# A change to a kernel

A Trainium2 kernel in Tile. Each change is traced through the code before it is run; then its result is given, and at the end why.

## The inputs

From the reference program:

~~~python
D_MODEL = 1024
BATCH = 1
SEQ = 1024
DEPTH = 2
N_MIXERS = 2
N_MLA_LAYERS = (DEPTH + 1) // 2
N_DIL_LAYERS = DEPTH // 2
MLA_HEADS = 16
MLA_NOPE = 64
MLA_ROPE = 32
MLA_QK = MLA_NOPE + MLA_ROPE
MLA_V = 64
Q_LORA = 3 * D_MODEL // 8
KV_LORA = D_MODEL // 4
MLA_IN = Q_LORA + KV_LORA + MLA_ROPE
ROPE_THETA = 10000.0
Q_BLOCK = 128
DIL_GROUPS = ((128, 1), (512, 4), (2048, 16))
N_DIL_GROUPS = len(DIL_GROUPS)
DIL_HEADS = 16
DIL_HEAD_DIM = 64
DIL_IN = N_DIL_GROUPS * 3 * DIL_HEADS * DIL_HEAD_DIM
N_BUCKETS = 32
MAX_DISTANCE = 1024
D_FF = 4 * D_MODEL
N_MOD = 6
EPS = 1e-6
kernel_name = "hybrid_mla_dilated_encoder"
_drawn_inputs = setup_inputs
def setup_inputs(seed: int = 0) -> dict:
    key = jax.random.key(seed)
    ks = jax.random.split(key, 24)
    f32 = jnp.float32
    nrm = lambda k, shape, s: jax.random.normal(k, shape, f32) * s
    gain = lambda k, shape: 1.0 + 0.05 * jax.random.normal(k, shape, f32)
    D = D_MODEL
    return {
        "x": nrm(ks[0], (BATCH, SEQ, D), 1.0),
        "c": nrm(ks[1], (BATCH, D), 1.0),
        "positions": jnp.broadcast_to(jnp.arange(SEQ, dtype=jnp.int32), (BATCH, SEQ)),
        "ada_w": nrm(ks[2], (DEPTH, D, N_MOD * D), 0.5 * D ** -0.5),
        "ada_b": nrm(ks[3], (DEPTH, N_MOD * D), 0.02),
        "norm_mix": gain(ks[4], (DEPTH, D)),
        "norm_mlp": gain(ks[5], (DEPTH, D)),
        "mlp_w1": nrm(ks[6], (DEPTH, D, D_FF), D ** -0.5),
        "mlp_w2": nrm(ks[7], (DEPTH, D_FF, D), D_FF ** -0.5),
        "mla_w_in": nrm(ks[8], (N_MLA_LAYERS, D, MLA_IN), D ** -0.5),
        "mla_g_qa": gain(ks[9], (N_MLA_LAYERS, Q_LORA)),
        "mla_w_qb": nrm(ks[10], (N_MLA_LAYERS, Q_LORA, MLA_HEADS * MLA_QK), Q_LORA ** -0.5),
        "mla_g_kva": gain(ks[11], (N_MLA_LAYERS, KV_LORA)),
        "mla_w_kvb": nrm(ks[12], (N_MLA_LAYERS, KV_LORA, MLA_HEADS * (MLA_NOPE + MLA_V)), KV_LORA ** -0.5),
        "mla_g_q": gain(ks[13], (N_MLA_LAYERS, MLA_QK)),
        "mla_g_k": gain(ks[14], (N_MLA_LAYERS, MLA_QK)),
        "mla_w_o": nrm(ks[15], (N_MLA_LAYERS, MLA_HEADS * MLA_V, D), (MLA_HEADS * MLA_V) ** -0.5),
        "dil_w_in": nrm(ks[16], (N_DIL_LAYERS, D, DIL_IN), D ** -0.5),
        "dil_g_q": gain(ks[17], (N_DIL_LAYERS, N_DIL_GROUPS, DIL_HEAD_DIM)),
        "dil_g_k": gain(ks[18], (N_DIL_LAYERS, N_DIL_GROUPS, DIL_HEAD_DIM)),
        "dil_w_o": nrm(ks[19], (N_DIL_LAYERS, DIL_HEADS * DIL_HEAD_DIM, D), (DIL_HEADS * DIL_HEAD_DIM) ** -0.5),
        "rel_bias": nrm(ks[20], (N_BUCKETS, N_DIL_GROUPS * DIL_HEADS), 0.3),
    }
def setup_inputs(seed=0):
    import zlib
    import numpy as np
    out = dict(_drawn_inputs(seed))
    spreads = {}
    factors = {'norm_mix': 8.0,
     'mla_g_qa': 8.0,
     'mla_w_qb': 2.748,
     'mla_g_kva': 8.0,
     'mla_g_q': 8.0,
     'mla_g_k': 8.0,
     'dil_g_q': 8.0,
     'dil_g_k': 8.0,
     'rel_bias': 5.849}
    for name, (base, spread) in spreads.items():
        noise = np.random.default_rng([zlib.crc32(name.encode()), seed]).standard_normal(out[name].shape)
        drawn = base * np.exp(spread * noise) if base else spread * noise
        out[name] = jnp.asarray(drawn.astype(out[name].dtype))
    for name, factor in factors.items():
        out[name] = (out[name] * factor).astype(out[name].dtype)
    return out
~~~

## The kernel

This version passes the check below. Parts that the changes do not touch are left out, as marked.

~~~python
import math
from contextlib import ExitStack
from fractions import Fraction
import concourse.bass as bass
import concourse.tile as tile
from concourse import mybir
from concourse.masks import make_identity
F32 = mybir.dt.float32
F32R = mybir.dt.float32r
F16 = mybir.dt.float16
BF16 = mybir.dt.bfloat16
I32 = mybir.dt.int32
# ... lines 13 to 15 left out
PSUM = bass.MemoryType.PSUM
DRAM = bass.MemoryType.DRAM
P = 128
D = 1024
S = 1024
NT = 8
ND = 8
EPS = 1e-6
H = 16
# ... lines 25 to 32 left out
TURN = "0.15915494309189533576888376337251436203445964574045644874766734405889679763422653509011380276625308595607"
# ... lines 34 to 55 stand in the diff
        self.n += 1
        return f"{s}_{self.n}"
    def G(self, name, shape=(P, 1024), dt=F32R):
        return self.gp.tile(list(shape), dt, tag="g", name=self.nm(name))
    def T(self, name, shape=(P, 512), dt=F32, tag="t2"):
        return self.tp.tile(list(shape), dt, tag=tag, name=self.nm(name))
    def sm(self, name, n, dt=F32, bufs=6):
        return self.sp.tile([P, n], dt, tag=f"s{n}", bufs=bufs, name=self.nm(name))
    def C(self, name, shape, dt=F32):
        return self.cp.tile(list(shape), dt, tag=name, name=name)
    def M(self, name, shape, dt=F32):
        return self.mp.tile(list(shape), dt, tag=name, name=name)
    def setup(self):
        nc, a = self.nc, self.a
        nc.scalar.preload_act_table_set("natural_log_exp_and_others")
        self.ident = self.C("ident", [P, P])
# ... lines 72 to 77 stand in the diff
        nc = self.nc
# ... lines 79 to 82 left out
        nc.scalar.activation(l, ms, AF.Ln, bias=self.eps)
# ... lines 84 to 89 left out
    def split(self, hi, lo, src, lo_eng=None):
        nc = self.nc
        nc.scalar.activation(hi, src, AF.Copy)
        (lo_eng or nc.vector).tensor_tensor(lo, src, hi.bitcast(F32), op=ALU.subtract)
    def consts(self, psp):
# ... lines 95 to 102 left out
        ps = psp.tile([P, 512], F32, tag="b1", name=self.nm("psc"))
        nc.tensor.transpose(ps[:, 0:128], rows, self.ident)
        nc.tensor.transpose(ps[:, 128:133], rows2[0:5, :], self.ident[0:5, 0:5])
        self.colc = self.C("colc", [P, 136])
# ... lines 107 to 111 left out
        nc.vector.tensor_scalar(e, e, 1.0, None, op0=ALU.add)
# ... lines 113 to 155 stand in the diff
        ms = self.sm("xms", 4)
        for i in range(4):
            junk = self.G("xj", dt=F32)
            nc.scalar.activation(junk, xs[half * 4 + i], AF.Square, scale=1.0 / 32.0, accum_out=ms[:, i : i + 1])
        r = self.rstd(ms, 4, "xr")
        out = []
        for i in range(4):
            g = self.G("xh", dt=F32)
# ... lines 164 to 182 stand in the diff
        mm(out, lh, rl, start=False, stop=False)
        mm(out, ll, rh, start=False, stop=last)
    def load(self, src, shape, name, dt=F32, alloc=None):
        g = (alloc or self.G)(name, shape, dt)
        self.nc.sync.dma_start(out=g, in_=src)
        return g
    def wsplit(self, src, shape, name, row=None, gain=None, alloc=None):
        nc = self.nc
        raw = self.load(src, shape, name + "r")
        hi, lo = ((alloc or self.G)(name + k, shape) for k in "hl")
        if row is not None:
            nc.gpsimd.tensor_tensor(raw, raw, row, op=ALU.mult)
        if gain is not None:
            nc.scalar.activation(hi, raw, AF.Copy, scale=gain)
            nc.vector.scalar_tensor_tensor(lo, raw, gain, hi.bitcast(F32), op0=ALU.mult, op1=ALU.subtract)
        else:
            self.split(hi, lo, raw)
        return hi, lo
# ... lines 201 to 203 left out
        pos = self.M("posc", [P, 8], I32)
# ... lines 205 to 214 left out
        ang, a1, a2, acc, pr, t, it = mk("ang"), mk("a1", F32R), mk("a2"), mk("acc"), mk("pr"), mk("itf"), mk("it", I32)
        tt(v3(ang), posf.unsqueeze(2).broadcast_to([P, 8, 16]), inv.unsqueeze(1).broadcast_to([P, 8, 16]), op=ALU.mult)
# ... lines 217 to 255 left out
    def rope(self, eng, out, x, t, n, name):
# ... lines 257 to 264 left out
        u = self.mp.tile([P, n, 16], F32, tag="rp", bufs=3, name=self.nm(name + "u2"))
        w = self.mp.tile([P, n, 16], F32, tag="rp", bufs=3, name=self.nm(name + "w2"))
# ... lines 267 to 286 stand in the diff
                    nc.scalar.activation(junk[:, 0:384], ps[:, 0, 0:384], AF.Square, scale=QL ** -0.5,
# ... lines 288 to 296 left out
                for c in range(5):
                    pt = psp.tile([P, 512], F32, tag="b1", name=self.nm("pslt"))
                    for i in range(4):
                        nc.tensor.transpose(pt[:, i * P : (i + 1) * P], lats[i][:, c * P : (c + 1) * P], self.ident)
                    sl = slice(half * 512, half * 512 + 512)
                    self.split(latT[0][c][:, sl], latT[1][c][:, sl], pt)
# ... lines 303 to 309 stand in the diff
        gk = self.M("gk", [P, QK])
        nc.sync.dma_start(out=gq, in_=a["mla_g_q"].broadcast_to([P, QK]))
# ... lines 312 to 319 left out
        with tc.tile_pool(name="psB", bufs=2, space=PSUM, reuse_waits="tile") as psp:
# ... lines 321 to 371 left out
        OT, OTs, heads = [], [], {}
        with tc.tile_pool(name="psC", bufs=2, space=PSUM, reuse_waits="tile") as psp:
# ... lines 374 to 410 left out
                    u["ps"] = psp.tile([P, 1024], F32, tag="s", name=self.nm("pss"))
# ... lines 412 to 417 left out
                    nc.vector.tensor_reduce(m, u["ps"], op=ALU.min, axis=AX.X)
# ... lines 419 to 437 left out
                    avs[h] = psp.tile([P, 2, 256], F32, tag="av", bufs=1, name=self.nm("pav"))
# ... lines 439 to 461 left out
            for n in range(N + 13):
# ... lines 463 to 468 left out
                    transp(us[(n - 5) // 4], (n - 5) % 4)
# ... lines 470 to 478 stand in the diff
            for p0, n, src in xsrc(t):
                nc.sync.dma_start(out=x[p0 : p0 + n, :], in_=src)
# ... lines 481 to 486 stand in the diff
                    ks = slice(b * 512, (b + 1) * 512)
                    for d in range(ND):
                        self.mm3(ps[:, ks], OTs[d][0][:, ts], OTs[d][1][:, ts], wo[d][0][:, ks], wo[d][1][:, ks],
                                 d == 0, d == ND - 1)
                y = self.G("y", dt=F32)
# ... lines 492 to 498 stand in the diff
            def up(c):
                w1 = [self.wsplit(a["mlp_w1"][l, g * 512 : (g + 1) * 512, c * 256 : (c + 1) * 256]
                                  .rearrange("(d p) f -> p d f", p=P), (P, 4, 256), "w1") for g in range(2)]
                us = [[self.X(f"u{k}") for k in range(2)] for _ in range(2)]
                for half in range(2):
                    for f in range(2):
                        ps = psp.tile([P, 512], F32, tag="u", bufs=3, name=self.nm("psu"))
                        fs = slice(f * P, (f + 1) * P)
# ... lines 507 to 513 stand in the diff
                        nc.vector.tensor_tensor(r, r, r, op=ALU.mult)
                        hs = slice(half * 512, (half + 1) * 512)
                        self.split(us[f][0][:, hs], us[f][1][:, hs], r)
                return us
            def down(c, us):
                w2 = [self.wsplit(a["mlp_w2"][l, (2 * c + f) * P : (2 * c + f + 1) * P, :], (P, 1024), "w2", row=gate)
                      for f in range(2)]
                for t in range(NT):
                    ts = slice(t * P, (t + 1) * P)
                    ps = psp.tile([P, 1024], F32, tag="y", name=self.nm("psy"))
                    for b in range(2):
                        ks = slice(b * 512, (b + 1) * 512)
                        for f in range(2):
                            self.mm3(ps[:, ks], us[f][0][:, ts], us[f][1][:, ts], w2[f][0][:, ks], w2[f][1][:, ks],
                                     f == 0, f == 1)
# ... lines 529 to 576 stand in the diff
            else:
                segs = [(1, 64, 0, 63), (65, 63, 1, 0)]
                nc.vector.memset(dl, 0)
# ... lines 580 to 612 stand in the diff
                    PAD = 256
                    pk = g1.tile([P, PAD + S + 512], I32, name=f"pk{g}", tag="pk")
# ... lines 615 to 626 left out
                    for t in range(NT):
# ... lines 628 to 630 left out
                        elif g == 1:
                            tok = lambda j: t // 2 + 4 * ((t % 2) * P - 64 + j)
                            q0 = t // 2 + 4 * (t % 2) * P
                            pq = pos[:, q0 : q0 + 4 * 127 + 1 : 4].unsqueeze(1)
                        else:
# ... lines 636 to 642 stand in the diff
                                nc.vector.tensor_tensor(
                                    dl.rearrange("p k (r l) -> p k r l", r=2),
                                    key.unsqueeze(2).unsqueeze(3).broadcast_to([P, 8, 2, 64]),
                                    pq.broadcast_to([P, 8, 2, 64]), op=ALU.subtract)
# ... lines 647 to 656 stand in the diff
                                    nc.tensor.matmul(ps[:, kb].rearrange("p h q -> p (h q)"), X[:, kb, :], Dm[k],
                                                     start=k == 0, stop=k == 2)
                            bt = gp.tile([P, H, 8, 4], F32, name=self.nm("gb"), tag="gb")
# ... lines 660 to 666 stand in the diff
            return [(0, P, dram[t * P : (t + 1) * P, :])]
        if g == 1:
# ... lines 669 to 680 stand in the diff
        mkp = lambda name, bufs: ctx.enter_context(tc.tile_pool(name=name, bufs=bufs, reuse_waits="tile"))
        dpool = mkp("dil", 2)
        psp = ctx.enter_context(tc.tile_pool(name="psD", bufs=8, space=PSUM, reuse_waits="tile"))
        D_ = lambda name, shape, dt, bufs: dpool.tile(list(shape), dt, tag=name, bufs=bufs, name=self.nm(name))
        PS = lambda name, dt=F32: psp.tile([P, 512], dt, tag="b", name=self.nm(name))
# ... lines 686 to 698 left out
        def weights(c0s, name):
            out = []
            for half in range(2):
                raw = self.G(name + "r", (P, 4, 256), F32)
                o = 0
                for c0, n in c0s:
                    nc.sync.dma_start(out=raw[:, :, o : o + n],
                                      in_=w_in[half * 512 : (half + 1) * 512, c0 : c0 + n].rearrange("(d p) f -> p d f", p=P))
                    o += n
                hi, lo = self.G(name + "h", (P, 4, 256)), self.G(name + "l", (P, 4, 256))
                self.split(hi, lo, raw)
                out.append((hi, lo))
# ... lines 711 to 723 stand in the diff
            r4 = r.rearrange("p (i e) -> p i e", e=64)
            nc.scalar.activation(v4[:, :, 0:64], p4, AF.Copy)
# ... lines 726 to 728 left out
            if g == 2:
                for i in range(2):
# ... lines 731 to 740 stand in the diff
                nc.sync.dma_start(out=VS[t][64:128], in_=vst[0:64, i])
# ... lines 742 to 752 stand in the diff
            nc.scalar.activation(sq, ps, AF.Square, scale=0.125)
            nc.vector.tensor_reduce(ms, sq.rearrange("p (n e) -> p n e", e=64), op=ALU.add, axis=AX.X)
# ... lines 755 to 790 left out
        def scores(u, t):
# ... lines 792 to 798 stand in the diff
            w0 = min(max(P * t - 64, 0), S - 256)
# ... lines 800 to 805 left out
            lo, hi = span(g, t)
# ... lines 807 to 822 left out
        def ptrans(u, t, p):
            blocks = [(64, 0)] if u["g"] == 2 else [(0, 0), (128, 1)]
            ps = PS("pspt")
            n = len(blocks)
            for e in range(2):
                for c, b in blocks:
                    nc.tensor.transpose(ps[:, (n * e + b) * P : (n * e + b + 1) * P], p[:, e, c : c + P], self.ident)
            pT = D_("pT", (P, 2, 4 * P), F16, 2)
            nc.scalar.activation(pT[:, 0, 0 : 2 * n * P], ps[:, 0 : 2 * n * P], AF.Copy)
            nc.vector.tensor_tensor(pT[:, 1, 0 : 2 * n * P], ps[:, 0 : 2 * n * P], pT[:, 0, 0 : 2 * n * P], op=ALU.subtract)
            return pT
# ... lines 834 to 844 left out
            nc.vector.tensor_reduce(u["U"][:, t, :].rearrange("p (e d) -> p e d", e=2),
                                    ps[:, 0:384].rearrange("p (e k d) -> p e d k", e=2, k=3), op=ALU.add, axis=AX.X)
            if t == 7:
                finish(u)
        OTs = []
        merged = {}
        def finish(u):
# ... lines 852 to 908 left out
            hi, lo = self.G("oTh"), self.G("oTl")
# ... lines 910 to 915 left out
            if pr < 6:
                for k, x in enumerate((hi, lo)):
                    nc.sync.dma_start(out=oTd[pr, k], in_=x.bitcast(F32))
                OTs.append(None)
            else:
# ... lines 921 to 971 stand in the diff
# ... lines 972 to 974 left out
def program(tc, a):
    nc = tc.nc
# ... lines 977 to 1023 stand in the diff
# ... lines 1024 to 1027 left out
def shape_constants():
# ... lines 1029 to 1031 left out
    for i in range(32):
        if i < 16:
            lo, hi = -(th[i + 1] - 1), -th[i]
# ... lines 1035 to 1059 left out
~~~

## The check

Each version is built for the chip and then run in the instruction-level simulator with its race detector on. The run must end, and the outputs must be finite and agree with the reference within bounds. A version can fail by a data race, a semaphore race, a deadlock, NaN or inf, wrong values, a read of memory that it has not written, or a refusal by the build. The simulator fills memory that was never written with NaN and refuses most reads of bytes that still belong to an earlier tile. Tile gives a tile its slot at its first write; tiles of one tag take their slots in the order in which the code first writes them, while other ready work may be reordered; a deadlock over slots is found when the kernel is built.

## Change 1, to the kernel above

~~~diff
--- before.py
+++ after.py
@@ -34,22 +34,22 @@
 SIN = [6.283185307179272, -41.34170223990397, 81.60524914911338, -76.70584755192637, 42.058135154406145,
        -15.081487582176214, 3.6658800799569424]
 class K:
-    def __init__(self, ctx, tc, a, ng=31):
+    def __init__(self, ctx, tc, a, ng=30):
         self.ctx, self.tc, self.nc, self.a = ctx, tc, tc.nc, a
         nc = tc.nc
         self.cp = ctx.enter_context(tc.tile_pool(name="const", bufs=1))
         self.gp = ctx.enter_context(tc.tile_pool(name="gran", bufs=ng))
-        self.tp = ctx.enter_context(tc.tile_pool(name="tmp", bufs=3))
+        self.tp = ctx.enter_context(tc.tile_pool(name="tmp", bufs=4))
         self.sp = ctx.enter_context(tc.tile_pool(name="small", bufs=4))
         self.dp = ctx.enter_context(tc.tile_pool(name="scratch", bufs=1, space=DRAM))
         self.n = 0
         self.ax = None
-    def aux(self, n=16):
-        self.ax = self.tc.tile_pool(name=self.nm("aux"), bufs=n, reuse_waits="tile")
-        self.ap = self.ax.__enter__()
+    def aux(self, n=15):
+        self.ax = ExitStack()
+        self.ap = self.ax.enter_context(self.tc.tile_pool(name=self.nm("aux"), bufs=n, reuse_waits="tile"))
+        self.dap = self.ax.enter_context(self.tc.tile_pool(name=self.nm("ada"), bufs=3, reuse_waits="tile"))
     def aux_end(self):
-        self.ax.__exit__(None, None, None)
-        self.ax = None
+        self.ax.close()
     def X(self, name, shape=(P, 1024), dt=F32R):
         return self.ap.tile(list(shape), dt, tag="x", name=self.nm(name))
     def nm(self, s):
@@ -72,6 +72,8 @@
         make_identity(nc, self.ident)
         self.ones = self.C("ones", [P, P])
         nc.vector.memset(self.ones, 1.0)
+        self.mods = {}
+        self.gates = self.dp.tile([4, 1024], F32, name="gates")
         self.eps = self.C("eps", [P, 1])
         nc.vector.memset(self.eps, EPS)
     def rstd(self, ms, n, name):
@@ -113,43 +115,40 @@
         nc.vector.reciprocal(e, e)
         self.cond = self.C("cond", [P, 8])
         nc.vector.tensor_tensor(self.cond, cc, e, op=ALU.mult)
-    def ada_acc(self, l, s):
+    def ada_half(self, l, s, half, psp, tag):
         nc = self.nc
         w = self.a["ada_w"][l].rearrange("(p j) n -> p j n", j=8)
-        acc = self.G("adacc", dt=F32)
+        acc = self.dap.tile([P, 512], F32, tag="acc", bufs=2, name=self.nm("adacc"))
+        c0 = s * 1024 + half * 512
         for j in range(8):
-            g = self.G("adaw", dt=F32)
-            nc.sync.dma_start(out=g, in_=w[:, j, s * 1024 : (s + 1) * 1024])
+            g = self.dap.tile([P, 512], F32, tag="w", bufs=3, name=self.nm("adaw"))
+            nc.sync.dma_start(out=g, in_=w[:, j, c0 : c0 + 512])
             if j == 0:
                 nc.vector.tensor_scalar(acc, g, self.cond[:, 0:1], None, op0=ALU.mult)
             else:
                 nc.vector.scalar_tensor_tensor(acc, g, self.cond[:, j : j + 1], acc, op0=ALU.mult, op1=ALU.add)
-        return acc
-    def ada_col(self, l, s, psp):
-        nc = self.nc
-        acc = self.ada_acc(l, s)
-        ps = psp.tile([P, 512], F32, tag="b1", name=self.nm("psac"))
-        for d in range(ND):
+        ps = psp.tile([P, 512], F32, tag=tag, bufs=1 if tag == "m" else None, name=self.nm("psac"))
+        if s % 3 == 2:
+            row = self.T("grow")[0:1, :]
+            nc.sync.dma_start(out=row, in_=self.a["ada_b"][l : l + 1, c0 : c0 + 512])
+            nc.tensor.matmul(ps[0:1, :], self.ones[:, 0:1], acc, start=True, stop=True)
+            nc.vector.tensor_tensor(row, ps[0:1, :], row, op=ALU.add)
+            nc.sync.dma_start(out=self.gates[l * 2 + s // 3 : l * 2 + s // 3 + 1, half * 512 : half * 512 + 512], in_=row)
+            return
+        m = self.mods.setdefault((l, s), None)
+        if m is None:
+            m = self.mods[(l, s)] = self.C(f"mod{l}{s}", [P, 8])
+        for d in range(4):
             nc.tensor.matmul(ps[:, d : d + 1], acc[:, d * P : (d + 1) * P], self.ones[:, 0:1], start=True, stop=True)
-        m = self.C(f"mod{l}{s}", [P, 8])
-        nc.vector.tensor_tensor(m, ps[:, 0:8], self.colc[:, l * 48 + s * 8 : l * 48 + s * 8 + 8], op=ALU.add)
-        return m
-    def ada_mod(self, l, s, psp, gcol):
-        nc = self.nc
-        sc = self.ada_col(l, s + 1, psp)
-        sh = self.ada_col(l, s, psp)
-        nc.vector.scalar_tensor_tensor(sc, sc, 1.0, self.colc[:, gcol : gcol + 8], op0=ALU.add, op1=ALU.mult)
-        return sc, sh
-    def ada_gate(self, l, s, psp, tag="b1"):
-        nc = self.nc
-        acc = self.ada_acc(l, s)
-        br = self.G("gbrow", dt=F32)
-        nc.sync.dma_start(out=br, in_=self.a["ada_b"][l : l + 1, s * 1024 : (s + 1) * 1024].broadcast_to([P, 1024]))
-        g = self.G("gate", dt=F32)
-        for h in range(2):
-            ps = psp.tile([P, 512], F32, tag=tag, name=self.nm("psag"))
-            nc.tensor.matmul(ps, self.ones, acc[:, h * 512 : (h + 1) * 512], start=True, stop=True)
-            nc.vector.tensor_tensor(g[:, h * 512 : (h + 1) * 512], ps, br[:, h * 512 : (h + 1) * 512], op=ALU.add)
+        o = slice(half * 4, half * 4 + 4)
+        c = l * 48 + s * 8 + half * 4
+        nc.vector.tensor_tensor(m[:, o], ps[:, 0:4], self.colc[:, c : c + 4], op=ALU.add)
+        if s % 3 == 1:
+            c = (96 if s == 1 else 112) + l * 8 + half * 4
+            nc.vector.scalar_tensor_tensor(m[:, o], m[:, o], 1.0, self.colc[:, c : c + 4], op0=ALU.add, op1=ALU.mult)
+    def gate(self, l, k, alloc=None):
+        g = (alloc or self.G)("gate", dt=F32)
+        self.nc.sync.dma_start(out=g, in_=self.gates[l * 2 + k : l * 2 + k + 1, :].broadcast_to([P, 1024]))
         return g
     def xhat(self, xs, half, spill=None):
         nc = self.nc
@@ -164,19 +163,33 @@
             nc.vector.tensor_scalar(g, xs[half * 4 + i], r[:, i : i + 1], None, op0=ALU.mult)
             out.append(g)
         return out
-    def hT_half(self, xh, am, sh, psp, tag="b1"):
+    def hT_half(self, xh, mods, psp, tag, H=None, half=0, stage=None):
         nc = self.nc
-        Hh = [[self.G(f"hT{k}", [P, 2, 512]) for _ in range(4)] for k in range(2)]
+        sh, am = mods
+        if H is None:
+            Hh = [[self.G(f"hT{k}", [P, 2, 512]) for _ in range(4)] for k in range(2)]
+            at = lambda k, d: Hh[k][d // 2][:, d % 2, :]
+        else:
+            at = lambda k, d: H[k][d][:, half * 512 : (half + 1) * 512]
+        xT = []
         for d in range(ND):
             ps = psp.tile([P, 512], F32, tag=tag, name=self.nm("pst"))
             for i in range(4):
                 nc.tensor.transpose(ps[:, i * P : (i + 1) * P], xh[i][:, d * P : (d + 1) * P], self.ident)
-            t = self.T("ht")
-            nc.vector.tensor_scalar(t, ps, am[:, d : d + 1], sh[:, d : d + 1], op0=ALU.mult, op1=ALU.add)
-            self.split(Hh[0][d // 2][:, d % 2, :], Hh[1][d // 2][:, d % 2, :], t)
-        return Hh
-    def hs(self, Hh, k, d, t):
-        return Hh[t // 4][k][d // 2][:, d % 2, (t % 4) * P : (t % 4 + 1) * P]
+            if stage is not None:
+                if d % 2 == 0:
+                    xT.append(stage("xT", (P, 2, 512), F32))
+                nc.scalar.activation(xT[-1][:, d % 2, :], ps, AF.Copy)
+            else:
+                xT.append(ps)
+                self.modulate(at(0, d), at(1, d), ps, am, sh, d)
+        if stage is not None:
+            return at, xT
+        return at
+    def modulate(self, hi, lo, x, am, sh, d):
+        t = self.T("ht")
+        self.nc.vector.tensor_scalar(t, x, am[:, d : d + 1], sh[:, d : d + 1], op0=ALU.mult, op1=ALU.add)
+        self.split(hi, lo, t)
     def mm3(self, out, lh, ll, rh, rl, first, last):
         mm = self.nc.tensor.matmul
         mm(out, lh, rh, start=first, stop=False)
@@ -267,20 +280,23 @@
         eng.tensor_tensor(u, x2, cos, op=ALU.mult)
         eng.tensor_tensor(w, x1, sin, op=ALU.mult)
         eng.tensor_tensor(out[:, :, 16:32], u, w, op=ALU.add)
-    def mla(self, Hh):
+    def mla(self, wi, Hs, filler):
         nc, a, tc = self.nc, self.a, self.tc
-        wi = [self.wsplit(a["mla_w_in"][0, d * P : (d + 1) * P, :], (P, 672), "wi", alloc=self.X if d < 7 else None) for d in range(ND)]
         latT = [[self.X(f"latT{k}") for _ in range(5)] for k in range(2)]
         krw = self.M("krw", [P, 8, 32])
         kr = self.M("kr", [P, 8, 32])
         with tc.tile_pool(name="psA", bufs=2, space=PSUM, reuse_waits="tile") as psp:
             for half in range(2):
                 lats = []
+                h = Hs[half]()
                 for t in range(half * 4, half * 4 + 4):
+                    for f in filler.pop(0) if filler else ():
+                        f(psp, "b1")
+                    tl = slice((t % 4) * P, (t % 4 + 1) * P)
                     ps = psp.tile([P, 2, 512], F32, tag="b2", name=self.nm("psin"))
                     for o, n, b in ((0, 384, 0), (384, 288, 1)):
                         for d in range(ND):
-                            self.mm3(ps[:, b, 0:n], self.hs(Hh, 0, d, t), self.hs(Hh, 1, d, t),
+                            self.mm3(ps[:, b, 0:n], h(0, d)[:, tl], h(1, d)[:, tl],
                                      wi[d][0][:, o : o + n], wi[d][1][:, o : o + n], d == 0, d == ND - 1)
                     ms = self.sm("lms", 2)
                     junk = self.G("lj", dt=F32)
@@ -303,7 +319,7 @@
         for t in range(NT):
             self.rope(nc.vector, kr[:, t : t + 1, :], krw[:, t : t + 1, :], t, 1, "kr")
         krss = self.M("krss", [P, 8])
-        krsq = self.M("krsq", [P, 8, 32])
+        krsq = self.T("krsq", [P, 8, 32])
         nc.vector.tensor_tensor(krsq, krw, krw, op=ALU.mult)
         nc.vector.tensor_reduce(krss, krsq, op=ALU.add, axis=AX.X)
         gq = self.M("gq", [P, QK])
@@ -470,9 +486,9 @@
                 if 0 <= n - 9 < N:
                     av(us[(n - 9) // 4], (n - 9) % 4)
         return OTs
-    def proj_res(self, OTs, w_o, gate, xsrc, xg=False):
+    def proj_res(self, OTs, w_o, gate, xsrc, filler, xg=False):
         nc = self.nc
-        wo = [self.wsplit(w_o[d * P : (d + 1) * P, :], (P, 1024), "wo", alloc=self.X if xg else None) for d in range(ND)]
+        wo = [self.wsplit(w_o[d * P : (d + 1) * P, :], (P, 1024), "wo", alloc=self.X if xg and d < 7 else None) for d in range(ND)]
         xs = []
         for t in range(NT):
             x = (self.G if xg else self.X)("x", dt=F32)
@@ -481,6 +497,8 @@
             xs.append(x)
         with self.tc.tile_pool(name="psO", bufs=3, space=PSUM, reuse_waits="tile") as psp:
             for t in range(NT):
+                for f in filler.pop(0) if filler else ():
+                    f(psp, "m")
                 ts = slice(t * P, (t + 1) * P)
                 ps = psp.tile([P, 1024], F32, tag="y", name=self.nm("psy"))
                 for b in range(2):
@@ -492,7 +510,7 @@
                 nc.vector.tensor_tensor(y, ps, gate, op=ALU.mult)
                 nc.vector.tensor_tensor(xs[t], xs[t], y, op=ALU.add)
         return xs
-    def mlp(self, l, Hh, gate, xs):
+    def mlp(self, l, h, gate, xs, filler):
         nc, a = self.nc, self.a
         NC = FF // 256
         with self.tc.tile_pool(name="psM", bufs=2, space=PSUM, reuse_waits="tile") as psp:
@@ -507,7 +525,7 @@
                         for d in range(ND):
                             w = w1[d // 4]
                             self.mm3(ps, w[0][:, d % 4, fs], w[1][:, d % 4, fs],
-                                     Hh[half][0][d // 2][:, d % 2, :], Hh[half][1][d // 2][:, d % 2, :],
+                                     h[half](0, d), h[half](1, d),
                                      d == 0, d == ND - 1)
                         r = self.T("relu")
                         nc.scalar.activation(r, ps, AF.Relu)
@@ -529,48 +547,54 @@
                     nc.vector.tensor_tensor(xs[t], xs[t], ps, op=ALU.add)
             us = up(0)
             for c in range(NC):
+                for f in filler.pop(0) if filler else ():
+                    f(psp, "m")
                 nxt = up(c + 1) if c + 1 < NC else None
                 down(c, us)
                 us = nxt
-    def bias_tables(self, psp):
-        nc, a, tc = self.nc, self.a, self.tc
-        HS = P * 384
-        self.bias = [[self.dp.tile([9, H, HS], F32, name=f"bias{g}")] for g in range(3)]
-        bp = self.ctx2.enter_context(tc.tile_pool(name="bias", bufs=1, reuse_waits="tile"))
-        bnd = self.C("bnd", [P, 2])
-        nc.sync.dma_start(out=bnd, in_=a["bounds"][:, 0:2])
-        pos = self.G("posrow", (P, S), I32)
-        nc.sync.dma_start(out=pos, in_=a["positions"].broadcast_to([P, S]))
-        d1 = self.G("d1", (1, S), I32)
-        d2 = self.G("d2", (1, S), I32)
+    def bias_check(self):
+        nc, a = self.nc, self.a
+        self.HS = P * 384
+        self.bias = [self.dp.tile([9, H, self.HS], F32, name=f"bias{g}") for g in range(3)]
+        pos, d1, d2 = (self.G(n, (1, S), I32) for n in ("cpos", "d1", "d2"))
         df = self.G("df", (1, S), F32)
-        mx = bp.tile([1, 1], F32, name="dmx")
-        fl = bp.tile([1, 1], I32, name="dfl")
+        mx, fl = self.C("dmx", [1, 1]), self.C("dfl", [1, 1], I32)
         n = S - 1
-        nc.vector.tensor_tensor(d1[:, 0:n], pos[0:1, 1:S], pos[0:1, 0:n], op=ALU.subtract)
+        nc.sync.dma_start(out=pos, in_=a["positions"])
+        nc.vector.tensor_tensor(d1[:, 0:n], pos[:, 1:S], pos[:, 0:n], op=ALU.subtract)
         nc.vector.tensor_tensor(d2[:, 0:n], d1[:, 0:n], d1[:, 0:1].broadcast_to([1, n]), op=ALU.subtract)
         nc.vector.tensor_copy(df[:, 0:n], d2[:, 0:n])
         nc.vector.tensor_reduce(mx, df[:, 0:n], op=ALU.max, axis=AX.X, apply_absolute_value=True)
         nc.vector.tensor_scalar(fl, mx, 0.0, None, op0=ALU.is_equal)
         self.even = nc.values_load(fl[0:1, 0:1], min_val=0, max_val=1,
                                    skip_runtime_bounds_check_because="a comparison gives 0 or 1")
-        tab = bp.tile([P, 48], F32, name="tab")
+    def bias_setup(self, bp, pos):
+        nc, a = self.nc, self.a
+        nc.sync.dma_start(out=pos, in_=a["positions"].broadcast_to([P, S]))
+        bnd = bp.tile([P, 2], F32, tag="bnd", name=self.nm("bnd"))
+        nc.sync.dma_start(out=bnd, in_=a["bounds"][:, 0:2])
+        tab = bp.tile([P, 48], F32, tag="tab", name=self.nm("tab"))
         for k in range(4):
             nc.sync.dma_start(out=tab[32 * k : 32 * k + 32, :], in_=a["rel_bias"])
         parts = []
         for k in range(3):
-            tb = bp.tile([P, 48], BF16, name=f"tab{k}")
+            tb = bp.tile([P, 48], BF16, tag=f"tab{k}", name=self.nm("tabp"))
             nc.vector.tensor_copy(tb, tab)
             if k < 2:
                 nc.vector.tensor_tensor(tab, tab, tb, op=ALU.subtract)
             parts.append(tb)
-        def onehot(out, delta, dfl, t):
-            nc.vector.tensor_copy(dfl, delta)
-            q = dfl.partition_size()
-            nc.vector.tensor_scalar(t, dfl, bnd[0:q, 0:1], None, op0=ALU.is_ge)
-            nc.vector.scalar_tensor_tensor(out, dfl, bnd[0:q, 1:2], t, op0=ALU.is_le, op1=ALU.mult)
+        return pos, bnd, parts
+    def onehot(self, bnd, out, delta, dfl, t):
+        nc = self.nc
+        nc.vector.tensor_copy(dfl, delta)
+        q = dfl.partition_size()
+        nc.vector.tensor_scalar(t, dfl, bnd[0:q, 0:1], None, op0=ALU.is_ge)
+        nc.vector.scalar_tensor_tensor(out, dfl, bnd[0:q, 1:2], t, op0=ALU.is_le, op1=ALU.mult)
+    def bias_even(self, bp, psp, tag):
+        nc = self.nc
+        pos, bnd, parts = self.bias_setup(bp, self.G("posrow", (P, S), I32))
         for g, dil in enumerate((1, 4, 16)):
-            dl = bp.tile([32, 129], I32, name=f"dl{g}")
+            dl = bp.tile([32, 129], I32, tag="dl", name=self.nm("dl"))
             p32 = pos[0:32, :]
             if g < 2:
                 segs = [(0, 129, 0, 64)]
@@ -580,33 +604,37 @@
             for m, cnt, k0, q0 in segs:
                 nc.vector.tensor_tensor(dl[:, m : m + cnt], p32[:, k0 * dil : (k0 + cnt - 1) * dil + 1 : dil],
                                         p32[:, q0 * dil : q0 * dil + 1].broadcast_to([32, cnt]), op=ALU.subtract)
-            X = bp.tile([32, 129], BF16, name=f"oh{g}")
-            dfl = bp.tile([32, 129], F32, name=f"dlf{g}")
-            t = bp.tile([32, 129], F32, name=f"dlt{g}")
-            onehot(X, dl, dfl, t)
-            ps = psp.tile([P, 512], F32, tag="b1", name=self.nm("psb"))
+            X = bp.tile([32, 129], BF16, tag="oh", name=self.nm("oh"))
+            dfl = bp.tile([32, 129], F32, tag="dlf", name=self.nm("dlf"))
+            t = bp.tile([32, 129], F32, tag="dlt", name=self.nm("dlt"))
+            self.onehot(bnd, X, dl, dfl, t)
+            ps = psp.tile([P, 512], F32, tag=tag, bufs=1 if tag == "m" else None, name=self.nm("psb"))
             for k in range(3):
                 nc.tensor.matmul(ps[0:H, 0:129], parts[k][0:32, g * H : (g + 1) * H], X, start=k == 0, stop=k == 2)
-            V = bp.tile([H, 384], F32, name=f"bv{g}")
+            V = bp.tile([H, 384], F32, tag="bv", name=self.nm("bv"))
             nc.vector.memset(V, NEG)
             lo, hi = (0, 129) if g < 2 else (1, 128)
             nc.vector.tensor_copy(V[:, lo:hi], ps[0:H, lo:hi])
             src = V.unsqueeze(1).broadcast_to([H, P, 384])
             if g < 2:
-                nc.sync.dma_start(out=self.bias[g][0][8].rearrange("h (q c) -> h q c", c=384), in_=src)
+                nc.sync.dma_start(out=self.bias[g][8].rearrange("h (q c) -> h q c", c=384), in_=src)
             else:
-                f2 = self.dp.tile([H, HS], F32, name="f2")
+                f2 = self.dp.tile([H, self.HS], F32, name="f2")
                 nc.sync.dma_start(out=f2.rearrange("h (q c) -> h q c", c=384), in_=src)
                 v383 = lambda x: x[:, 0 : P * 383].rearrange("h (q c) -> h q c", c=383)
                 for half in range(2):
                     q = slice(64 * half, 64 * half + 64)
                     own, other = 64 + 64 * half, 128 - 64 * half
                     neg = 200 + 60 * half
-                    dst, f = v383(self.bias[g][0][8]), v383(f2)
+                    dst, f = v383(self.bias[g][8]), v383(f2)
                     nc.sync.dma_start(out=dst[:, q, own : own + 64], in_=f[:, q, own : own + 64])
                     nc.sync.dma_start(out=dst[:, q, other : other + 64], in_=f[:, q, neg : neg + 64])
+    def bias_any(self):
+        nc, a, tc = self.nc, self.a, self.tc
         with tc.If(self.even == 0):
-            with tc.tile_pool(name="gen", bufs=2) as gp, tc.tile_pool(name="gen1", bufs=1) as g1:
+            with tc.tile_pool(name="gen", bufs=2) as gp, tc.tile_pool(name="gen1", bufs=1) as g1, \
+                    tc.tile_pool(name="genp", bufs=3, space=PSUM) as psp:
+                pos, bnd, parts = self.bias_setup(g1, g1.tile([P, S], I32, name="gpos"))
                 msk = g1.tile([P, 2, 256], F32, name="msk")
                 nc.sync.dma_start(out=msk, in_=a["bounds"][:, 2:514].rearrange("p (a b) -> p a b", a=2))
                 for g, dil in enumerate((1, 4, 16)):
@@ -636,7 +664,7 @@
                             tok = lambda j: 2 * t + (j - 64) // 64 + 16 * ((j - 64) % 64)
                             pq = pos.rearrange("p (l r) -> p r l", r=16)[:, 2 * t : 2 * t + 2, :].unsqueeze(1)
                         for j0 in range(64, 192, 32) if g == 2 else range(0, 256, 32):
-                            dl = self.G("gd", (P, 8, P), I32)
+                            dl = gp.tile([P, 8, P], I32, name=self.nm("gd"), tag="gd")
                             k0 = PAD + tok(j0)
                             key = pk[:, k0 : k0 + 28 * dil + 1 : 4 * dil]
                             if g == 2:
@@ -647,10 +675,10 @@
                             else:
                                 nc.vector.tensor_tensor(dl, key.unsqueeze(2).broadcast_to([P, 8, P]),
                                                         pq.broadcast_to([P, 8, P]), op=ALU.subtract)
-                            fd = self.G("gf", (P, 8, P), F32)
-                            ft = self.G("gt", (P, 8, P), F32)
+                            fd = gp.tile([P, 8, P], F32, name=self.nm("gf"), tag="gf")
+                            ft = gp.tile([P, 8, P], F32, name=self.nm("gt"), tag="gt")
                             X = gp.tile([P, 8, P], BF16, name=self.nm("gx"), tag="gx")
-                            onehot(X, dl, fd, ft)
+                            self.onehot(bnd, X, dl, fd, ft)
                             ps = psp.tile([P, 8, H, 4], F32, tag="b1", name=self.nm("psg"))
                             for kb in range(8):
                                 for k in range(3):
@@ -660,7 +688,7 @@
                             mk = msk[:, 1 if g == 2 else 0, j0 : j0 + 32].rearrange("p (k q) -> p k q", q=4)
                             nc.vector.tensor_tensor(bt, ps.rearrange("p k h q -> p h k q"),
                                                     mk.unsqueeze(1).broadcast_to([P, H, 8, 4]), op=ALU.add)
-                            dst = self.bias[g][0][t][:, 0 : P * 383].rearrange("h (q c) -> q h c", c=383)
+                            dst = self.bias[g][t][:, 0 : P * 383].rearrange("h (q c) -> q h c", c=383)
                             nc.sync.dma_start(out=dst[:, :, j0 : j0 + 32], in_=bt.rearrange("p h k q -> p h (k q)"))
     def perm(self, dram, g, t):
         if g == 0:
@@ -669,12 +697,7 @@
             return [(0, P, dram.rearrange("(l r) d -> r l d", r=4)[t // 2, (t % 2) * P : (t % 2 + 1) * P, :])]
         v = dram.rearrange("(l r) d -> r l d", r=16)
         return [(64 * i, 64, v[2 * t + i]) for i in range(2)]
-    def load_perm(self, dram, g, t, name, alloc=None):
-        x = (alloc or self.G)(name, (P, 1024), F32)
-        for p0, n, src in self.perm(dram, g, t):
-            self.nc.sync.dma_start(out=x[p0 : p0 + n, :], in_=src)
-        return x
-    def dil(self, xhd, am, sh):
+    def dil(self, hT):
         nc, a, tc = self.nc, self.a, self.tc
         w_in = a["dil_w_in"][0]
         ctx = ExitStack()
@@ -711,13 +734,10 @@
             return out
         def project(Hh, w, ps, i, t):
             for d in range(ND):
-                self.mm3(ps[:, i * 256 : (i + 1) * 256], self.hs(Hh, 0, d, t), self.hs(Hh, 1, d, t),
+                self.mm3(ps[:, i * 256 : (i + 1) * 256], Hh[0][d][:, t * P : (t + 1) * P], Hh[1][d][:, t * P : (t + 1) * P],
                          w[d // 4][0][:, d % 4, :], w[d // 4][1][:, d % 4, :], d == 0, d == ND - 1)
-        def vstep(Hh, w, VS, g, tp):
-            ps = PS("psv")
-            for i in range(2):
-                project(Hh, w, ps, i, 2 * tp + i)
-            vst = D_("vst", (P, 2, 4, 192), BF16, 1) if g < 2 else D_("vs", (P, 2, 4, 192), BF16, 7)
+        def vstep(ps, VS, g, tp):
+            vst = D_("vst", (P, 2, 4, 192), BF16, 1) if g < 2 else D_("vs", (P, 2, 4, 192), BF16, 8)
             p4 = ps.rearrange("p (i h e) -> p (i h) e", i=2, e=64)
             v4 = vst.rearrange("p i h e -> p (i h) e")
             r = self.T("vr")
@@ -731,10 +751,10 @@
                     VS[2 * tp + i] = vst[:, i]
                 return
             if tp == 0:
-                vs = D_("vs", (P, 2, 4, 192), BF16, 7)
+                vs = D_("vs", (P, 2, 4, 192), BF16, 8)
                 VS[0], VS[1] = vs[:, 0], vs[:, 1]
                 nc.gpsimd.memset(VS[0][0:64], 0)
-            vs = D_("vs", (P, 2, 4, 192), BF16, 7)
+            vs = D_("vs", (P, 2, 4, 192), BF16, 8)
             VS[2 * tp + 2], VS[2 * tp + 3] = vs[:, 0], vs[:, 1]
             for i in range(2):
                 t = 2 * tp + i
@@ -742,11 +762,8 @@
                 nc.sync.dma_start(out=VS[t + 1][0:64], in_=vst[64:128, i])
             if tp == 3:
                 nc.gpsimd.memset(VS[8][64:128], 0)
-        def qkstep(u, tp):
+        def qkstep(u, tp, ps):
             g = u["g"]
-            ps = PS("psqk")
-            for i in range(2):
-                project(u["H"], u["w"], ps, i, 2 * tp + i)
             p8 = ps.rearrange("p (n e) -> p n e", e=64)
             sq = self.T("dsq")
             ms = self.sm("dms", 8)
@@ -792,7 +809,7 @@
             g, pr = u["g"], u["pr"]
             bt = D_("bt", (P, 2, 256), F32, 2)
             idx = self.even * (8 - t) + t
-            src = self.bias[g][0][bass.ds(idx, 1), 2 * pr : 2 * pr + 2, 0 : P * 383]
+            src = self.bias[g][bass.ds(idx, 1), 2 * pr : 2 * pr + 2, 0 : P * 383]
             b0, b1 = (64, 192) if g == 2 else (0, 256)
             nc.sync.dma_start(out=bt[:, :, b0:b1], in_=src.rearrange("o h (q c) -> q (o h) c", c=383)[:, :, b0:b1])
             ps = PS("pss")
@@ -921,51 +938,83 @@
                 OTs.append((hi, lo))
         def cols(g, kind, h, n):
             return (g * 3 + kind) * 1024 + h * 64
-        V = {}
-        pend = {}
-        def at(k, f):
-            pend.setdefault(k, []).append(f)
-        def run_pending(n):
-            for f in pend.pop(n, []):
-                f()
-        def att(tiles, n):
-            for u, t in tiles:
-                p = scores(u, t)
-                def tr(u=u, t=t, p=p):
-                    pT = ptrans(u, t, p)
-                    at(n + 2, lambda: av(u, t, pT))
-                at(n + 1, tr)
-        def chain(u, tp, n):
-            s4 = qkstep(u, tp)
-            at(n + 1, lambda: stacks(u, tp, s4))
-            tiles = [(u, 2 * tp - 1), (u, 2 * tp)] if tp else [(u, 0)]
-            at(n + 2, lambda: att(tiles, n + 2))
-            if tp == 3:
-                at(n + 3, lambda: att([(u, 7)], n + 3))
-        n = 0
+        steps = []
         for g in range(3):
-            Hh = []
-            for half in range(2):
-                xh = [self.load_perm(xhd, g, 4 * half + i, "xhp") for i in range(4)]
-                Hh.append(self.hT_half(xh, am, sh, psp, tag="b"))
             for pr in range(8):
-                qd = pr // 2
                 if pr % 2 == 0:
-                    V[(g, qd)] = {}
-                    vw = weights([(cols(g, 2, 4 * qd, 256), 256)], "wv")
-                u = {"g": g, "pr": pr, "H": Hh, "q": {}, "V": V[(g, qd)]}
-                u["w"] = weights([(cols(g, 0, 2 * pr, 128), 128), (cols(g, 1, 2 * pr, 128), 128)], "wqk")
-                u["k"] = D_("kT", (P, 2, S), F32R, 2)
-                u["U"] = self.G("U", (P, 8, P), F32)
-                for tp in range(4):
-                    if pr % 2 == 0:
-                        vstep(Hh, vw, V[(g, qd)], g, tp)
-                    chain(u, tp, n)
-                    n += 1
-                    run_pending(n)
-        while pend:
-            n += 1
-            run_pending(n)
+                    steps += [("v", g, pr, tp) for tp in range(4)]
+                steps += [("qk", g, pr, tp) for tp in range(4)]
+        steps += [None] * 3
+        units, VSs, wts = {}, {}, {}
+        scored, ready, stacking = [], [], None
+        def fetch(n):
+            if n < len(steps) and steps[n] is not None and steps[n][3] == 0:
+                kind, g, pr, _ = steps[n]
+                if kind == "v":
+                    wts[n] = weights([(cols(g, 2, 2 * pr, 256), 256)], "wv")
+                else:
+                    wts[n] = weights([(cols(g, 0, 2 * pr, 128), 128), (cols(g, 1, 2 * pr, 128), 128)], "wqk")
+        fetch(0)
+        group = 0
+        for n, step in enumerate(steps):
+            fetch(n + 4)
+            ps = None
+            if step is not None:
+                kind, g, pr, tp = step
+                if g != group:
+                    form = "p (l r) -> p r l" if g == 1 else "p (b l a) -> p a b l"
+                    k0 = dict(r=4) if g == 1 else dict(a=4, b=4)
+                    new = [[None] * ND for _ in range(2)]
+                    for d in range(ND):
+                        for k in range(2):
+                            x = new[k][d] = self.G("hTp")
+                            src = hT[k][d].bitcast(F32).rearrange(form, **k0)
+                            dst = x.rearrange("p (r l) -> p r l", r=4) if g == 1 else x.rearrange("p (a b l) -> p a b l", a=4, b=4)
+                            e = (2 * d + k) % 3
+                            for q in range(1 if g == 1 else 4):
+                                o, i = (dst, src) if g == 1 else (dst[:, q], src[:, q])
+                                if e == 0:
+                                    nc.scalar.activation(o, i, AF.Copy)
+                                elif e == 1:
+                                    nc.vector.tensor_copy(o, i)
+                                else:
+                                    nc.gpsimd.tensor_scalar(o, i, 1.0, 1.0, op0=ALU.mult, op1=ALU.mult)
+                    hT, group = new, g
+                if tp == 0:
+                    w = wts.pop(n)
+                    if kind == "v":
+                        VSs[(g, pr // 2)] = {}
+                    else:
+                        u = {"g": g, "pr": pr, "q": {}, "V": VSs[(g, pr // 2)], "k": D_("kT", (P, 2, S), F32R, 2),
+                             "U": self.G("U", (P, 8, P), F32)}
+            pT = [(u_, t_, ptrans(u_, t_, p_)) for u_, t_, p_ in scored]
+            if step is not None:
+                ps = PS("psproj")
+                project(hT, w, ps, 0, 2 * tp)
+            for x in pT:
+                av(*x)
+            scored = [(u_, t_, scores(u_, t_)) for u_, t_ in ready]
+            if step is not None:
+                project(hT, w, ps, 1, 2 * tp + 1)
+            if stacking is not None:
+                stacks(*stacking)
+                u_, tp_ = stacking[:2]
+                ready = carry + ([(u_, 2 * tp_ - 1), (u_, 2 * tp_)] if tp_ else [(u_, 0)])
+                carry = [(u_, 7)] if tp_ == 3 else []
+            else:
+                ready, carry = (carry if n else []), []
+            stacking = None
+            if step is not None:
+                if kind == "v":
+                    vstep(ps, VSs[(g, pr // 2)], g, tp)
+                else:
+                    stacking = (u, tp, qkstep(u, tp, ps))
+        for _ in range(3):
+            pT = [(u_, t_, ptrans(u_, t_, p_)) for u_, t_, p_ in scored]
+            for x in pT:
+                av(*x)
+            scored = [(u_, t_, scores(u_, t_)) for u_, t_ in ready]
+            ready, carry = carry, []
         ctx.close()
         for pr in range(6):
             OTs[pr] = tuple(self.G("oT") for k in range(2))
@@ -977,47 +1026,57 @@
     with ExitStack() as ctx:
         k = K(ctx, tc, a)
         k.setup()
+        xrow = lambda t: a["x"][0, t * P : (t + 1) * P, :]
+        xs = [k.load(xrow(t), (P, 1024), "x") for t in range(4)]
+        k.bias_check()
+        k.bias_any()
+        k.aux()
+        mctx = ExitStack()
+        k.mp = mctx.enter_context(tc.tile_pool(name="mla", bufs=1))
         with tc.tile_pool(name="ps0", bufs=3, space=PSUM, reuse_waits="tile") as psp:
-            with ExitStack() as k.ctx2:
-                k.consts(psp)
-                k.bias_tables(psp)
-            k.aux()
-            am, sh = k.ada_mod(0, 0, psp, 96)
-            xs = [k.load(a["x"][0, t * P : (t + 1) * P, :], (P, 1024), "x") for t in range(NT)]
-            Hh = [k.hT_half(k.xhat(xs, h), am, sh, psp) for h in range(2)]
-            mctx = ExitStack()
-            k.mp = mctx.enter_context(tc.tile_pool(name="mla", bufs=1))
+            k.consts(psp)
+            at, xT = k.hT_half(k.xhat(xs, 0), (None, None), psp, "b1", stage=k.G)
+            wi = [k.wsplit(a["mla_w_in"][0, d * P : (d + 1) * P, :], (P, 672), "wi", alloc=k.X if d < 7 else None)
+                  for d in range(ND)]
+            for s in (1, 0):
+                for half in range(2):
+                    k.ada_half(0, s, half, psp, "b1")
+            xs += [k.load(xrow(t), (P, 1024), "x") for t in range(4, 8)]
+            mods = k.mods[(0, 0)], k.mods[(0, 1)]
+            for d in range(ND):
+                k.modulate(at(0, d), at(1, d), xT[d // 2][:, d % 2, :], mods[1], mods[0], d)
             k.rope_tables()
-            gate = k.ada_gate(0, 2, psp)
-        OTs = k.mla(Hh)
+            at1 = k.hT_half(k.xhat(xs, 1), mods, psp, "b1")
+        ada = lambda l, s, half: (lambda psp, tag: k.ada_half(l, s, half, psp, tag))
+        fill = [[] for _ in range(4)] + [[ada(0, 2, 0)], [ada(0, 2, 1)]]
+        OTs = k.mla(wi, [lambda: at, lambda: at1], fill)
         mctx.close()
-        xs = k.proj_res(OTs, a["mla_w_o"][0], gate, lambda t: [(0, P, a["x"][0, t * P : (t + 1) * P, :])])
-        with tc.tile_pool(name="ps1", bufs=2, space=PSUM, reuse_waits="tile") as psp:
-            am, sh = k.ada_mod(0, 3, psp, 112)
-            gate = k.ada_gate(0, 5, psp)
-            Hh = [k.hT_half(k.xhat(xs, h), am, sh, psp) for h in range(2)]
-        k.mlp(0, Hh, gate, xs)
+        fill = [[ada(0, s, h)] for s in (4, 3, 5) for h in range(2)]
+        xs = k.proj_res(OTs, a["mla_w_o"][0], k.gate(0, 0), lambda t: [(0, P, xrow(t))], fill)
+        h = []
+        with tc.tile_pool(name="ps1", bufs=4, space=PSUM, reuse_waits="tile") as psp:
+            for half in range(2):
+                h.append(k.hT_half(k.xhat(xs, half), (k.mods[(0, 3)], k.mods[(0, 4)]), psp, "b1"))
+        with tc.tile_pool(name="bias", bufs=1) as bp:
+            fill = [[] for _ in range(2)] + [[lambda psp, tag: k.bias_even(bp, psp, tag)]]
+            fill += [[ada(1, s, half)] for s in (1, 0, 2, 4, 3, 5) for half in range(2)]
+            k.mlp(0, h, k.gate(0, 1), xs, fill)
         xd = k.dp.tile([S, D], F32, name="xd")
-        xhd = k.dp.tile([S, D], F32, name="xhd")
-        with tc.tile_pool(name="ps2", bufs=2, space=PSUM, reuse_waits="tile") as psp:
-            am, sh = k.ada_mod(1, 0, psp, 104)
-        for half in range(2):
-            xh = k.xhat(xs, half)
-            for i in range(4):
-                t = 4 * half + i
-                nc.sync.dma_start(out=xd[t * P : (t + 1) * P, :], in_=xs[t])
-                nc.sync.dma_start(out=xhd[t * P : (t + 1) * P, :], in_=xh[i])
+        H = [[k.G("hT") for _ in range(ND)] for _ in range(2)]
+        with tc.tile_pool(name="ps2", bufs=4, space=PSUM, reuse_waits="tile") as psp:
+            for half in range(2):
+                k.hT_half(k.xhat(xs, half), (k.mods[(1, 0)], k.mods[(1, 1)]), psp, "b1", H=H, half=half)
+        for t in range(NT):
+            nc.sync.dma_start(out=xd[t * P : (t + 1) * P, :], in_=xs[t])
         k.aux_end()
-        OTs = k.dil(xhd, am, sh)
+        OTs = k.dil(H)
         k.aux()
-        with tc.tile_pool(name="ps3", bufs=2, space=PSUM, reuse_waits="tile") as psp:
-            gate = k.ada_gate(1, 2, psp)
-        xs = k.proj_res(OTs, a["dil_w_o"][0], gate, lambda t: k.perm(xd, 2, t), xg=True)
-        with tc.tile_pool(name="ps4", bufs=2, space=PSUM, reuse_waits="tile") as psp:
-            am, sh = k.ada_mod(1, 3, psp, 120)
-            gate = k.ada_gate(1, 5, psp)
-            Hh = [k.hT_half(k.xhat(xs, h), am, sh, psp) for h in range(2)]
-        k.mlp(1, Hh, gate, xs)
+        xs = k.proj_res(OTs, a["dil_w_o"][0], k.gate(1, 0), lambda t: k.perm(xd, 2, t), [], xg=True)
+        h = []
+        with tc.tile_pool(name="ps4", bufs=4, space=PSUM, reuse_waits="tile") as psp:
+            for half in range(2):
+                h.append(k.hT_half(k.xhat(xs, half), (k.mods[(1, 3)], k.mods[(1, 4)]), psp, "b1"))
+        k.mlp(1, h, k.gate(1, 1), xs, [])
         for t in range(NT):
             for p0, n, dst in k.perm(a["out"], 2, t):
                 nc.sync.dma_start(out=dst, in_=xs[t][p0 : p0 + n, :])
~~~

### Trace

1. Hunks in order.
 - `__init__`/`aux`: `ng` 31→30, `tmp` 3→4, aux 16→15 slots, new `ada` pool (`acc` 2 × 2 KiB, `w` 3 × 2 KiB).
 - `setup`: `mods` dict, DRAM tile `gates` [4,1024].
 - `ada_half`/`gate` replace `ada_col`, `ada_mod`, `ada_gate`.
 - `hT_half`: takes `stage` and `H`, returns an accessor; `modulate` split out.
 - `mla`, `proj_res`, `mlp`: fillers, PSUM tag `m`; `krsq` moves to `T`.
 - Bias: `bias_check`, `bias_setup`, `bias_even`, `bias_any`, own `genp`.
 - `dil`: on-chip regrouping, `vs` 7→8, explicit step loop.
 - `program`: new order.

2. PSUM banks. `ps0`: 3. `psA`: `b1` 2 + `b2` 2×2 = 6. `psO`: `y` 3×2 + `m` 1 = 7. `psM`: `u` 3 + `y` 2×2 + `m` 1 = 8. `genp` holds 3 tiles of 8·16·4·4 = 2 KiB and closes inside the `If`, before `ps0` opens. `psD` stays at 8. All fit the 8 banks the Trainium skill gives.

3. SBUF growth. With aux open: gran −4, aux −4, ada +10, tmp +2, `krsq` −1: about +3 KiB. In `dil`: gran −4, tmp +2, `vs` +3: about +1 KiB. The mla and dil pools are partly left out, so no total can be formed.

4. `ada_half` columns. `s=1` uses `96 + l*8`, `s=4` uses `112 + l*8`: 96, 104, 112, 120, as the four old `ada_mod` calls had. Each half fills `m[:, o]` of 4 columns. Gate rows are `l*2 + s//3`: 0,1,2,3. Gate reads are row 0 (after mla fillers), row 1 (after proj_res fillers), rows 2 and 3 (after mlp fillers). The mlp filler list is 3+12 = 15 entries for 16 chunks, so all are written first. `mods` is passed as (shift, scale) and unpacked `sh, am`; the order agrees.

5. Is anything in `ada_half` illegal? The matmul writes `ps[0:1, :]`, 512 fp32, one bank; DVE takes one PSUM input and one SBUF input. Column matmuls with `start=True` in one bank are complete groups at disjoint columns, and cleared bits leave data alone. Legal.

6. Start-up G slots. `xs[0:4]` 4, then `xh` 4, `xT` 4, `wi[7]` 2, `xs[4:8]` 4, first `Hh` 8, second `xh` 4, second `Hh` 8. The `Hh` tiles take slots only in `modulate`; the old `xs` and `xh` are free by then. With the seven tiles of `rope_tables` (`ang` to `it`) still live, the peak while the second `Hh` is written is 2+8+4+8+7 = 29 of 30.

7. `mla` X slots. `wi` holds 14 of 15; `latT` needs 10, first written by the half-0 split while `wi` is still needed by half 1. Can it stall? `latT[0][0]` takes the last slot, `latT[1][0]` waits. Half 1's `psin` matmuls use `b2`, and their results go to `lats`, so they do not depend on `latT`; they finish and free `wi`. G at that point is 8 (the first `Hh` is free by then) + 2 + 8 lats + junk, about 19 of 30 (the lats evacuation is left out).

8. The fillers at t=4 and t=5 add `psac` on `b1`, behind five `pslt` tiles that are stuck on `latT`. Do half 1's matmuls need `psac`? No: `psac` feeds only `row` and `gates`. The two fillers hold 2 `acc` tiles of 2 and 2 `grow` of 4 `T` slots. Once `wi` frees, `pslt` drains and `psac` follows. No cycle in the printed lines.

9. `proj_res`, first use: how the attention outputs share X is left out. The printed `xs[t]` needs 8 X; the matmuls write PSUM and `y` goes to G, neither needing `xs`.

10. First `mlp`, X: `xs` 8 + current `us` 4 + next `us` 4 = 16 against 15. The sixteenth, `us[1][1]` of the next chunk, waits for `down(c)`. Blocked splits hold two `relu` tiles (halves 0 and 1 of f=1) of 4 `T` slots; `u` banks are freed by the Relu, so `w1` is fully consumed. `down(c)` needs `w2`: G is 16 + gate 1 + `w1` 4 + `w2` 4 + raws, at most 28 with `posrow`. `down(c)` runs, frees the old `us`, and the wait ends.

11. Second `mlp`: `xs` 8 + h 16 + gate 1 = 25 G, leaving 5. `w1` peaks at hi, lo, raw, hi, lo = 5. `up(c+1)` needs 8 X of 15 and completes alone, freeing 4 G; then `w2` peaks at 5. Tight, but it progresses.

12. Second `proj_res`: OTs 16 + gate 1 + `wo[7]` 2 + `xs` 8 = 27, leaving 3 for raw and `y`; X holds 14 of 15.

13. Regrouping indices. Group 1: token 4l+r goes to column r·256+l, which is `perm(1,t)`. Group 2 source column b·256+4l+a means token 16l+4a+b; destination a·256+b·64+l, i.e. r=4a+b, column 64r+l. This agrees with `perm(2,t)`: tile t holds r=2t, 2t+1.

14. Regrouping slots: 16 old + 16 new would exceed 30. But each new tile copies one old tile, whose last reader is that copy, so one free slot suffices. Live then: 16 + `wv` 4 + prefetched `wqk` 4 + `U` and raw, about 26. Copies write F32R tiles, so the matmul operand type is kept.

15. `dil` loop. At qk step n `stacking` is set; n+1 stacks; n+2 scores; n+3 `ptrans` and `av`. At tp=3, `carry` holds tile 7, joined with the next unit's tile 0, or alone at a v step. At the end: first `None` stacks, second scores (5,6), third does their `av` and scores 7, the extra loop finishes 7. No tile is lost. `carry` is set at n=0 before use. Units start at multiples of 4, so `fetch(0)` and `fetch(n+4)` hit each.

16. `vs`: 5 tiles per quad; the next quad takes 2, then 1, 1, 1. The ninth (5+4) arrives at tp=2; the oldest tile is freed by `av` of tiles 0 and 1, already issued. `psproj` receives its second half after `scores`; the first group in that bank is complete, so `first_mm` of the second harms nothing.

17. Bias: positions are even, so the reads use index 8, written by `bias_even` at mlp chunk 2. `fl`, `mx` are const tiles; `bnd` and `parts` are written by `bias_setup` in either path. The `bias` pool closes before `aux_end`; nesting is LIFO.

18. Weighing: data order, indices and lifetimes trace clean. The riskiest new access is the `mla` filler on `b1` behind blocked `latT`, closed by `psin` sitting on `b2` with no need of the gate. Left open are hidden attention slots with X at 15 and unformed SBUF totals; a deadlock would be the likeliest failure. The forecast is a pass.

Verdict before the run: it passes the check (chance of passing: 75 in 100).

### Result

The version passed the check.

## Why change 1 passed

A near version deadlocked:

~~~text
DeadlockException: Deadlock detected!
Tile wol_7189_38904 (needed by I-38906, InstTensorTensor from kernel.py::95) is waiting for a slot of tag 'x' of pool 'aux_7163' (bufs=15); all of that tag's slots are held by woh_7167_38861, woh_7170_38867, woh_7173_38873, woh_7176_38879, woh_7179_38885, woh_7182_38891, woh_7185_38897, woh_7188_38903, wol_7168_38862, wol_7171_38868, wol_7174_38874, wol_7177_38880, wol_7180_38886, wol_7183_38892, wol_7186_38898.
Tile psy_7204_39090 (needed by I-39091, InstMatmult from kernel.py::195) is waiting for a slot of tag 'y' of pool 'psO' (bufs=3); all of that tag's slots are held by psy_7198_38934, psy_7200_38986, psy_7202_39038.
[cut]
~~~

From that version to this one:

~~~diff
--- before.py
+++ after.py
@@ -489,5 +489,5 @@
     def proj_res(self, OTs, w_o, gate, xsrc, filler, xg=False):
         nc = self.nc
-        wo = [self.wsplit(w_o[d * P : (d + 1) * P, :], (P, 1024), "wo", alloc=self.X if xg else None) for d in range(ND)]
+        wo = [self.wsplit(w_o[d * P : (d + 1) * P, :], (P, 1024), "wo", alloc=self.X if xg and d < 7 else None) for d in range(ND)]
         xs = []
         for t in range(NT):
~~~

The place where the near version stuck is the second `proj_res`, called with `xg=True`. It splits eight `w_o` blocks into `hi` and `lo`, 16 tiles, while change 1 lowers `aux` from 16 slots to 15. The code decides it: `mm3` reads both halves of `wo[d]` for every `d` in every `t`, so no `wo` slot is released before the last `t`.

`alloc=self.X if xg and d < 7 else None` puts 14 tiles in tag `x` and the pair for `d = 7` in tag `g`. There 16 `oT` tiles, the gate, that pair and eight `xs` make 27 of 30, leaving 3 for `raw` and `y`.

The near version sends all 16 to `x`. Its message lists eight `woh` and seven `wol` as holders; `wol_7189_38904`, the sixteenth, needed by the subtract in `split`, waits for a slot. No `psy` can finish without it, so three `psy` tiles hold tag `y` and `psy_7204_39090` waits behind them. Each side needs the other.

Before the change `aux(n=16)` held exactly 16, which protected `alloc=self.X if xg else None`. In the first `proj_res`, `xg` is False and the weights go to `g`.

On a chip. No chip run of this version is shown, and a pass in the simulator leaves that open.

The trace in hindsight. The forecast was right. Step 12 decided it: "`wo[7]` 2", 27 of 30 in `g`, "X holds 14 of 15"; all recount correctly. It did not say that 16 would not fit or that the slots stay held through every `t`.

Step 1 is false in listing `mla` under "fillers, PSUM tag `m`": `mla` calls `f(psp, "b1")`, as step 8 has it. Step 16's "5 tiles per quad" holds for groups 0 and 1 only: in group 2 `vstep` takes one `vs` tile per `tp`, four per quad.

Steps 3, 7 and 9 leaned on left-out lines: the SBUF totals, the latent evacuation and the attention's use of X. The pass settles those doubts for this build: the space fits and no slot cycle forms.

To carry over. When a pool loses a slot, recount each phase that filled it exactly, above all tiles that every later loop trip reads again; when some are moved to another tag, add up that tag's live tiles too.
